# A change to a kernel

A Trainium2 kernel in raw Bass. Each change is traced through the code before it is run; then its result is given, and at the end why.

## The inputs

From the reference program:

~~~python
D_MODEL = 1024
BATCH = 1
SEQ = 512
DEPTH = 1
HEAD_DIM = 64
ROPE_THETA = 10000.0
RMS_EPS = 1e-6
NEG_INF = -1e30
Q_BLOCK = 64
A_HEADS = 8
IDX_HEADS = 8
IDX_DIM = 32
DSA_TOPK_MAX = 256
B_HEADS = 8
B_KV_HEADS = 2
B_GROUP = B_HEADS // B_KV_HEADS
CMP_LEN = 32
CMP_STRIDE = 16
CMP_HIDDEN = 128
SLC_LEN = 64
SLC_TOPN = 16
WINDOW = 512
N_GROUPS = 4
EXPERTS_PER_GROUP = 8
N_EXPERTS = N_GROUPS * EXPERTS_PER_GROUP
TOP_K_INNER = 2
D_EXPERT = 256
MOE_BLOCK = 256
IN_SPLITS = (A_HEADS * HEAD_DIM, HEAD_DIM, HEAD_DIM, IDX_HEADS * IDX_DIM, IDX_DIM, IDX_HEADS,
             B_HEADS * HEAD_DIM, 6 * B_KV_HEADS * HEAD_DIM, 3 * B_HEADS, D_MODEL, D_MODEL)
IN_WIDTH = sum(IN_SPLITS)
SPLIT_POINTS = tuple(int(v) for v in np.cumsum(IN_SPLITS)[:-1])
DEPTH_2 = 2
MIX_WIDTH = D_MODEL
ATT_WIDTH = MIX_WIDTH // 2
FOURIER_WIDTH = MIX_WIDTH - ATT_WIDTH
N_HEADS = 8
HEAD_DIM_2 = ATT_WIDTH // (2 * N_HEADS)
V_HEAD_DIM = 2 * HEAD_DIM_2
N_FGROUPS = 4
Q_BLOCK_2 = 128
def setup_inputs(seed=0):
    out = dict(first_inputs(seed))
    for name, value in second_inputs(seed + 1).items():
        if name != "x":
            out[name + "_2"] = value
    return out
def setup_inputs(seed=0):
    import zlib
    import numpy as np
    out = dict(_drawn_inputs(seed))
    spreads = {}
    factors = {'pe_k': 8.0,
     'b_group': 8.0,
     'b_expert': 8.0,
     'norm_final': 2.699,
     'ln_in_g_2': 5.126,
     'ln_in_b_2': 3.022,
     'subln_g_2': 38.45,
     'b_f_2': 34.529,
     'ln1_g_2': 3.953,
     'ln1_b_2': 3.587,
     'ln2_g_2': 3.871,
     'ln2_b_2': 10.131}
    for name, (base, spread) in spreads.items():
        noise = np.random.default_rng([zlib.crc32(name.encode()), seed]).standard_normal(out[name].shape)
        drawn = base * np.exp(spread * noise) if base else spread * noise
        out[name] = jnp.asarray(drawn.astype(out[name].dtype))
    for name, factor in factors.items():
        out[name] = (out[name] * factor).astype(out[name].dtype)
    return out
~~~

## The kernel

This version passes the check below. Parts that the changes do not touch are left out, as marked.

~~~python
from contextlib import ExitStack
import math
import numpy as np
import concourse.bass as bass
from concourse import mybir
F32 = mybir.dt.float32
F32R = mybir.dt.float32r
I32 = mybir.dt.int32
U32 = mybir.dt.uint32
ALU = mybir.AluOpType
ACT = mybir.ActivationFunctionType
AX = mybir.AxisListType.X
P = 128
# ... lines 14 to 26 left out
RAW = 4
HL = 3
QA, KA, VA, QI, KI, WI, QB, KVB, GB = 0, 512, 576, 640, 896, 928, 936, 1448, 2216
LINE, LINE_AT = 512, 64
class Memory:
# ... lines 32 to 35 left out
        self.pos = 0
    def place(self, dt, *dims):
# ... lines 38 to 53 left out
    def f(self, *dims):
        return self.place(F32, *dims)
    def r(self, *dims):
        return self.place(F32R, *dims)
class Chain:
    def __init__(self, e, sem, n=0):
        self.e, self.sem, self.n = e, sem, n
    def wait(self, back=0):
        if self.n > back:
            self.e.wait_ge(self.sem, self.n - back)
    def inc(self, inst):
        inst.then_inc(self.sem, 1)
# ... lines 66 to 76 stand in the diff
        for c in cols:
            for k in range(0, kt, ks):
                chunks.append((v[:, k:k + ks, c:c + cw], ks, cw))
                if k + 2 * ks <= kt:
                    twins[len(chunks) - 1] = v[:, k:k + 2 * ks, c:c + cw]
    add("proj", io["w_in"], 8, 2, range(0, 2240, 448), 448)
    add("gates", io["w_in"], 8, 4, range(2240, 4288, 256), 256)
    for c in range(0, 1024, 256):
        add("branch", io["w_br_a"], 4, 4, [c], 256)
        add("branch", io["w_br_b"], 4, 4, [c], 256)
    add("wout", io["w_out"], 8, 2, (0, 512), 512)
    for x in range(NEXP + 1):
        if x < NEXP:
            add(f"up{x}", io["w_gate_up"][x], 8, 2, [0], 512, "(p k) n -> p k n")
        if x > 0:
            add(f"down{x - 1}", io["w_down"][x - 1], 2, 1, [0], 1024, "(p k) n -> p k n")
    for l in range(2):
        for n, c in enumerate((0, 512, 1024, 256, 768, 1280, 1536, 1792)):
            add(f"mix{l}", io["w_in_2"][l], 8, 4, [c], 256)
        add(f"dft{l}", io["c_dft"], 4, 2, [0], 512)
        wo = io["w_o_2"][l].rearrange("(k p) n -> p k n", p=P)
        at[f"wo{l}"] = len(chunks)
        for c in (0, 512):
            for k in (4, 6, 0, 2):
                chunks.append((wo[:, k:k + 2, c:c + 512], 2, 512))
        at[f"gu{l}"] = len(chunks)
        for f in range(0, 2816, 256):
            add("_", io["w_gu_2"][l], 8, 4, [f], 256)
# ... lines 105 to 135 stand in the diff
            held[c] = i
            place.append((c, cells[0], 16 * landed[cells[0]]))
            i += 1
    return loads, place, landed
def halves_places(n, apart, whole):
    place, before, last, r = [], [], {}, 0
    for i in range(n):
        if i in whole:
            place.append(None)
            before.append(None)
            continue
        s = HL if i in apart else r % HL
        r += i not in apart
        place.append(s)
        before.append(last.get(s))
        last[s] = i
    return place, before
def build_program(nc, io):
    with ExitStack() as ctx:
        sems = {}
        goes_on = {
# ... lines 157 to 173 left out
            "ff_s": ("tk", 99), "ff_u": ("rq_v", 0), "ff_h": ("cv", 10), "ff_l": ("ve0", 0),
        }
        products = [("pj", 15), ("gt", 8), ("mg", 8), ("wout", 6)]
        for l in range(2):
            products += [(f"fh{l}", 1), (f"k{l}", 1), (f"wo{l}", 6), (f"fg{l}", 1), (f"dn{l}", 1)]
        for i, (name, _) in enumerate(products):
            goes_on["mm_" + name] = ("mm", sum(n for _, n in products[:i]))
        goes_on.update({"mm_gate1": ("mm_gate0", 10), "mm_up1": ("mm_up0", 11), "res_dn0": ("res_wo0", 8), "res_wo1": ("res_wo0", 26),
                        "res_dn1": ("res_wo0", 34)})
        met = {}
        def sem(name):
            name = goes_on.get(name, (name,))[0]
            if name not in sems:
                sems[name] = ctx.enter_context(nc.semaphore("s_" + name))
            return sems[name]
        def at(name, n=0):
            return sem(name), goes_on.get(name, (name, 0))[1] + n
        M = Memory(nc)
        ti = M.place(I32, 96)
        bank = [ctx.enter_context(nc.psum_tensor(f"b{i}", [P, 512], F32)) for i in range(8)]
# ... lines 194 to 209 stand in the diff
        ident = M.f(P)
        zeros = M.f(256)
        mneg = M.f(4)
        eps = M.f(4)
        raw2 = [M.f(2, 1024) for _ in range(2)]
        raw = [x[:, i, :] for x in raw2 for i in range(2)]
        DUP = [M.f(512) for _ in range(2)]
        ring0 = M.pos
        whi = [M.r(1024) for _ in range(HL)]
        wlo = [M.r(1024) for _ in range(HL)]
        FX = M.pos
        PJ = M.f(4, 2240)
# ... lines 222 to 227 left out
        BD = M.f(2, 2, 128)
# ... lines 229 to 242 left out
        M.pos = HT1
# ... lines 244 to 265 left out
        M.pos = KQ
        KS = [M.f(512) for _ in range(3)]
        QS = [M.f(512) for _ in range(2)]
        M.pos = HT1
        QS.append(M.f(512))
        sm = M.f(3, 8)
        M.pos = TM1
# ... lines 273 to 277 left out
        M.pos = OAB
        OA = (M.r(4, 512), M.r(4, 512))
        OB = (M.r(4, 512), M.r(4, 512))
        M.pos = FX
# ... lines 282 to 287 left out
        M.pos = X1E
# ... lines 289 to 292 left out
        M.pos = X1E
        XTO = [(M.r(8, 128), M.r(8, 128)) for _ in range(2)]
        ATO = (M.r(2, 128), M.r(2, 128))
        M.pos = XN0
# ... lines 297 to 301 left out
        M.pos = HT0
# ... lines 303 to 308 left out
        M.pos = HT0 + 3072
# ... lines 310 to 335 left out
        M.pos = OW0
        raw2 += [M.f(2, 1024) for _ in range(3)] + late2[0:3]
        gains = M.f(2, 1024)
        assert M.pos <= M.size
        M.pos = ring0
        raw2 += [M.f(2, 1024) for _ in range(3)] + late2[3:7] + [gains]
        assert M.pos <= FX
        raw += [x[:, i, :] for x in raw2[2:] for i in range(2)]
        M.pos = M.size - 3072
        gF, gL, bL = M.f(1024), M.f(1024), M.f(1024)
        M.pos = X1E
# ... lines 347 to 352 left out
        lamb = M.f(8)
        LPm = M.f(4, 32)
        subg = M.f(4)
# ... lines 356 to 364 stand in the diff
        M.pos = LAY
        CThi, CTlo = M.r(8, 512), M.r(8, 512)
        QT, KT = (CThi[:, 0:4, :], CTlo[:, 0:4, :]), (CThi[:, 4:8, :], CTlo[:, 4:8, :])
# ... lines 368 to 371 left out
        EE0 = M.pos
# ... lines 373 to 378 left out
        UU0 = M.pos
# ... lines 380 to 383 left out
        M.pos = PT0
        c1, wf = M.f(256), M.f(512)
        M.pos = EE0 + 2048
        C1s, wfR = (M.r(256), M.r(256)), (M.r(512), M.r(512))
        M.pos = EE0
        gO, bO = M.f(1024), M.f(1024)
# ... lines 390 to 400 stand in the diff
        SA = M.f(11, 256)
        assert M.pos <= M.size
        M.pos = XS
        whi.append(M.r(1024))
        wlo.append(M.r(1024))
        EV = DUP
        Hs = X1
        def meet(e):
            met[e] = met.get(e, 0) + 4
            e.drain().then_inc(sem("meet"), 1)
            e.wait_ge(sem("meet"), met[e])
        def view(x, i):
            _, a, b = chunks[i]
            return x[:, 0:a * b].rearrange("p (a b) -> p a b", a=a)
        def flat(x, i):
            return x[:, 0:chunks[i][1] * chunks[i][2]]
        def load_chunks(e, first, end):
# ... lines 418 to 431 stand in the diff
                    e.wait_ge(*at("w_lo", halved_by(before)))
                elif RING <= cells[0] < GAINS:
                    e.wait_ge(*at("w_used", CH["up0"]))
                elif GATED <= cells[0] < RING:
                    e.wait_ge(*at("mg_v", 40))
                elif cells[0] >= TAIL:
                    e.wait_ge(*at("w_used", CH["wout"]))
                if len(cells) == 1:
                    e.dma_start(view(raw[cells[0]], i), chunks[i][0]).then_inc(sem(f"w_raw{cells[0]}"), 16)
                else:
# ... lines 442 to 476 stand in the diff
                i = halved["hi"]
# ... lines 478 to 489 stand in the diff
                halved["lo"] += 1
# ... lines 491 to 497 stand in the diff
        def landed_chunk(e, i):
            cell, of, n_landed = RX[i]
            e.wait_ge(*at(f"w_raw{of}", n_landed))
            return view(raw[cell], i)
# ... lines 502 to 505 left out
        def gemm_tail(e, name, units, xhi, xlo, banks, behind):
            w = []
            for t in range(NT):
                sl = slice(t * P, t * P + P)
                for n, (i, ks) in enumerate(units):
                    if t == 0:
                        w.append(chunk(e, i))
                    hi, lo = w[n]
                    for kk, k in enumerate(ks):
                        end = n == len(units) - 1 and kk == len(ks) - 1
                        m = mm3(e, bank[banks[t]][:, :], xhi[:, k, sl], xlo[:, k, sl], hi[:, kk, :], lo[:, kk, :], False, end)
                    if t == 3:
                        m.then_inc(sem("w_used"), 1)
# ... lines 519 to 521 left out
        def gemm_tok(e, name, c0, xhi, xlo, kt, width, banks, free, after=None, tail=0, behind=None, head=0):
            for j in range(len(banks)):
                last = tail if j == len(banks) - 1 else 0
                for s in range(0 if j else head, kt // 2 - last):
# ... lines 526 to 536 left out
                    m.then_inc(sem("w_used"), 1)
# ... lines 538 to 542 left out
        def tok_done(e, name, c0, kt, j, t):
            if t < 3:
                e.wait_ge(*at("mm_" + name, 3 * j + t + 1))
            else:
                e.wait_ge(*at("w_used", c0 + (j + 1) * (kt // 2)))
        def gemm_feat(e, name, c0, xhi, xlo, kt, bs, free, after=None):
            for s in range(kt // 4):
# ... lines 550 to 559 left out
                m.then_inc(sem("w_used"), 1)
                if after:
                    after(e, s)
        def feat_halves(e, name, c0, xhi, xlo, bs, u, amid):
# ... lines 564 to 579 left out
            m.then_inc(sem("w_used"), 2)
# ... lines 581 to 588 left out
        def turn_act(e, u, t, hi, banks):
            for g in range(2):
                pv = bank[banks[2 * (t % 2) + g]][:, :].rearrange("p (k n) -> p k n", k=4)
                e.wait_ge(*at("tr_pe", 8 * u + 2 * t + g + 1))
                e.activation(hi[:, 4 * g:4 * g + 4, t * P:t * P + P], pv, ACT.Copy).then_inc(sem("tr_hi"), 1)
        def turn_dve(e, u, t, hi, lo, banks):
            for g in range(2):
# ... lines 596 to 598 left out
                e.tensor_tensor(l, pv, fr(h), ALU.subtract).then_inc(sem("tr_lo"), 1)
# ... lines 600 to 602 left out
        def gained_act(e, n, t, hi, banks):
# ... lines 604 to 609 left out
            if t == 3:
                e.wait_ge(*at("tr_v", 6 * n + 6))
                e.activation(hi[:, 0:4, t * P:t * P + P], EV[0].rearrange("p (k n) -> p k n", k=4), ACT.Copy).then_inc(sem("tr_hi"), 1)
# ... lines 613 to 624 left out
        def gained_lo(e, n, t, hi, lo):
            for g in ((0, 1) if t < 3 else (1, 0)):
# ... lines 627 to 633 left out
                e.tensor_tensor(l, EV[g].rearrange("p (k n) -> p k n", k=4), fr(h), ALU.subtract).then_inc(sem("tr_lo"), 1)
        def settle(e, n, t, g, b):
# ... lines 636 to 638 left out
            e.tensor_tensor(Hs[:, t, :], Hs[:, t, :], b, ALU.add).then_inc(sem("ln_ov"), 1)
# ... lines 640 to 679 left out
        def ln_offset_dve(e, u, t, b):
            e.wait_ge(*at("ln_ga", 4 * u + t + 1))
            e.tensor_tensor(Hs[:, t, 384:1024], Hs[:, t, 384:1024], b[:, 384:1024], ALU.add).then_inc(sem("ln_ov"), 1)
# ... lines 683 to 710 left out
        def turns(e, n, banks):
# ... lines 712 to 776 left out
        def tensor_norm1(e):
            e.wait_ge(*at("const", 8))
            w = []
            def first_products(t):
                e.wait_ge(*at("tr_lo", 2 * t + 2))
                sl = slice(t * P, t * P + P)
                for s in range(HEAD):
# ... lines 784 to 789 left out
                    if t == 3:
                        m.then_inc(sem("w_used"), 1)
# ... lines 792 to 797 left out
        PJB = [B03, B47, B03, B47, B47]
# ... lines 799 to 802 left out
        def proj_out(e, j, t):
            dst, src = PJ[:, t, 448 * j:448 * j + 448], bank[PJB[j][t]][:, 0:448]
# ... lines 805 to 903 left out
        WA = [AC[:, q, 0:(q + 2) * P] for q in range(3)]
        WB = [TM[:, q, 0:(q + 2) * P] for q in range(3)]
        def vector_topk(e, r):
            src, dst = (WA, WB) if r % 2 == 0 else (WB, WA)
# ... lines 908 to 980 left out
        def scalar_second(e, s):
            e.wait_ge(*at("cp_w2", 2 * s + 2))
            e.wait_ge(*at("sc0", 4))
            for kvh in range(2):
                for h in range(2 if s == 0 else 4):
                    if s == 0:
                        r = slice(64 * h, 64 * h + 64)
                        out, src = kcT[r, kvh, 32 * h:32 * h + 31], bank[2][r, 32 * kvh:32 * kvh + 31]
                    else:
                        out, src = BD[32 * h:32 * h + 31, kvh, h // 2, 64 * (h % 2):64 * (h % 2) + 64], bank[2][0:31, 64 * kvh:64 * kvh + 64]
# ... lines 991 to 1241 left out
        place = {(k, n): p for p, (k, n, _) in enumerate(preps)}
# ... lines 1243 to 1282 left out
        def att_pv(e, k):
            b, qt, w, x = att_tile(k)
            _, kv, pr, first, last, cmp_, _ = branches[b]
# ... lines 1286 to 1528 left out
        def gained(e, j, t):
            h = slice(64 * j, 64 * j + 64)
            view = lambda x: x.rearrange("q (p k) -> q p k", k=8)[:, h, :]
# ... lines 1532 to 1822 left out
        def tensor_experts(e):
# ... lines 1824 to 1833 left out
            def gate_up(c, s):
# ... lines 1835 to 1845 left out
                m.then_inc(sem("w_used"), 1)
            def turn(c):
# ... lines 1848 to 1856 left out
            def down(c):
# ... lines 1858 to 1863 left out
                for f in range(2):
# ... lines 1865 to 1868 left out
                    m.then_inc(sem("w_used"), 1)
# ... lines 1870 to 1885 left out
        def scalar_experts(e):
            def tokens(c):
# ... lines 1888 to 1890 left out
                if c >= 2:
                    e.wait_ge(*at("w_used", CH[f"up{c - 2}"] + 4))
                e.activation(XT[i], pv, ACT.Copy).then_inc(sem("mo_th"), 1)
            tokens(0)
            for c in range(NEXP + 1):
                if c > 0:
                    e.wait_ge(*at("mo_at", c))
                    if c >= 3:
                        e.wait_ge(*at("w_used", CH[f"down{c - 3}"] + 2))
                    e.activation(AT[(c - 1) % 2], bank[6][:, 0:2 * CAP].rearrange("p (k n) -> p k n", k=2), ACT.Copy).then_inc(sem("mo_ah"), 1)
                if c < NEXP:
                    i = c % 2
                    e.wait_ge(*at("w_used", CH[f"up{c}"] + 4))
# ... lines 1904 to 1908 left out
                if c > 0:
                    d, i = c - 1, (c - 1) % 2
                    e.wait_ge(*at("w_used", CH[f"down{d}"] + 2))
                    if d >= 2:
                        e.wait_ge(*at(f"ys{i}", 16 * (d // 2)))
                    for h in range(2):
                        e.activation(YS[i][0:CAP, 512 * h:512 * h + 512], bank[2 + i][CAP * h:CAP * h + CAP, :], ACT.Copy).then_inc(sem("mo_y"), 1)
            e.wait_ge(*at("w_used", CH["mix0"]))
# ... lines 1917 to 2005 left out
        def scalar_over(e, j):
            for g in range(2):
                e.wait_ge(*at("ov_tt", 2 * j + g + 1))
                e.activation(XTO[j % 2][0][:, 4 * g:4 * g + 4, :], bank[4 + g][:, :].rearrange("p (k n) -> p k n", k=4), ACT.Copy).then_inc(sem("ov_th"), 1)
            for s in range(6):
# ... lines 2011 to 2013 left out
                e.activation(OWR[s % 2][0], OW[s % 2], ACT.Copy).then_inc(sem("ov_wh"), 1)
                if s == 3:
# ... lines 2016 to 2018 left out
                    e.activation(ATO[0], bank[6][:, 0:256].rearrange("p (k n) -> p k n", k=2), ACT.Copy).then_inc(sem("ov_ah"), 1)
            c = NEXP + j
            e.wait_ge(*at("ov_mm", 6 * j + 6))
            for n in range(2):
                e.activation(YS[0][:, 512 * n:512 * n + 512], bank[2 + n][:, :], ACT.Copy, scale=TBW[:, c:c + 1]).then_inc(sem("ov_y"), 1)
        def vector_over(e, j):
            for g in range(2):
                h, l = [x[:, 4 * g:4 * g + 4, :] for x in XTO[j % 2]]
                e.wait_ge(*at("ov_th", 2 * j + g + 1))
                e.tensor_tensor(l, bank[4 + g][:, :].rearrange("p (k n) -> p k n", k=4), fr(h), ALU.subtract).then_inc(sem("ov_tl"), 1)
            for s in range(6):
                e.wait_ge(*at("ov_wh", 6 * j + s + 1))
                e.tensor_tensor(OWR[s % 2][1], OW[s % 2], fr(OWR[s % 2][0]), ALU.subtract).then_inc(sem("ov_wl"), 1)
                if s == 3:
# ... lines 2033 to 2035 left out
                    e.tensor_tensor(ATO[1], bank[6][:, 0:256].rearrange("p (k n) -> p k n", k=2), fr(ATO[0]), ALU.subtract).then_inc(sem("ov_al"), 1)
        def gpsimd_over(e, j):
# ... lines 2038 to 2046 left out
                                             bass.IndirectOffsetOnAxis(OIi[:, j, k:k + 1].bitcast(U32), 0)).then_inc(sem(f"ov_w{s % 2}"), 16)
                else:
                    e.indirect_dma_start(OW[s % 2].rearrange("p a b -> p (a b)"), None, wd_rows,
                                         bass.IndirectOffsetOnAxis(OIi[:, j, 4 + s:5 + s].bitcast(U32), 0)).then_inc(sem(f"ov_w{s % 2}"), 16)
# ... lines 2051 to 2057 stand in the diff
            e.dma_start(bL, io["ln_in_b_2"].partition_broadcast(P)).then_inc(sem("gL"), 16)
        def sync_final(e):
            e.wait_ge(*at("over", 1))
            added_up(e)
            for t in range(NT):
                e.dma_start(YA[2 * t + 1], Y2[S + t * P:S + t * P + P, :]).then_inc(sem(f"ya{2 * t + 1}"), 16)
        def tensor_final(e):
            def turn(t):
                e.wait_ge(*at("ln_ap", t + 1))
                turn_pe(e, 2, t, X1[:, t, :], B03)
            for t in range(NT):
                turn(t)
            feat_halves(e, "fh0", CH["mix0"], NHhi, NHlo, (4, 5), 2, no_wait)
# ... lines 2071 to 2162 left out
        def job_done(e, l, j):
            if j in by_used:
                e.wait_ge(*at("w_used", CH[f"mix{l}"] + by_used[j]))
# ... lines 2166 to 2172 left out
        def bank_free(e, l, j, s):
# ... lines 2174 to 2177 left out
            else:
                before = [k for k in order[:order.index(j)] if jbank[k] == 7]
# ... lines 2180 to 2183 left out
        def block_job(e, l, j, halfway):
            kind, n = j[0], int(j[1])
            first = n % 2 == 0
            c0 = CH[f"mix{l}"] + BLK[f"{kind}{n - n % 2}"]
            o = lb(l)[jbank[j]]
            for tt in range(2 if kind == "V" else 1):
                for s in range(2):
# ... lines 2191 to 2201 left out
                    if not first and s == 0 and (kind != "V" or tt == 1):
                        m.then_inc(sem("w_used"), 1)
            return m
        def tensor_job(e, l, j, s=0, halfway=no_wait):
            kind, n = j[0], int(j[1])
# ... lines 2207 to 2236 left out
            if j in by_used:
                m.then_inc(sem("w_used"), 2 if kind == "D" else 1)
            else:
                m.then_inc(sem("jb_mm"), 1)
        def scalar_job(e, l, j):
            kind, n = j[0], int(j[1])
# ... lines 2243 to 2253 left out
            elif kind == "U":
                e.activation(UC[0][:, n, :], o[:, 0:2], ACT.Copy).then_inc(sem("uc_h"), 1)
# ... lines 2256 to 2263 left out
        def vector_job(e, l, j):
            kind, n = j[0], int(j[1])
# ... lines 2266 to 2293 left out
        def sums(p):
# ... lines 2295 to 2360 left out
        def q0_done(e, l, x):
            if x == 0:
                e.wait_ge(*at(f"mm_fh{l}", 1))
            elif x == 1:
                e.wait_ge(*at("w_used", CH[f"mix{l}"] + 2))
# ... lines 2366 to 2369 left out
        def scalar_mixer(e, l):
# ... lines 2371 to 2394 left out
            for s in range(NST + 3):
# ... lines 2396 to 2398 left out
                if 11 <= s < 15:
                    g = s - 11
                    e.wait_ge(*at("fold", 4 * (4 * l + g) + 4))
                    e.activation(UF[0][:, g, :], UU[:, g, :], ACT.Copy).then_inc(sem("uf_h"), 1)
# ... lines 2403 to 2421 left out
        def scalar_turn_p(e, l, k):
            e.wait_ge(*at("m_t", 2 * (NST * l + k) + 1))
            turned_free(e, l, k)
            e.activation(*turned(l, k, 0), ACT.Copy).then_inc(sem("m_h"), 1)
        def scalar_out(e, l, p):
# ... lines 2427 to 2429 left out
            e.activation(OO[p % 2], lb(l)[6][:, :], ACT.Copy).then_inc(sem("m_o"), 1)
# ... lines 2431 to 2433 left out
        def scalar_normed(e, l, p):
            job_left(e, l, f"B{p}")
            e.activation(CThi[:, p, :], OO[p % 2], ACT.Copy).then_inc(sem("n_h"), 1)
        def vector_normed(e, l, p):
            e.wait_ge(*at("n_h", 4 * l + p + 1))
            e.tensor_tensor(CTlo[:, p, :], OO[p % 2], fr(CThi[:, p, :]), ALU.subtract).then_inc(sem("n_l"), 1)
# ... lines 2440 to 2443 left out
        def vector_mixer(e, l):
# ... lines 2445 to 2458 left out
            for x in range(2):
                e.wait_ge(*at("qk0_h", 4 * l + x + 1))
                e.scalar_tensor_tensor(out=QT[1][:, x, :], in0=lb(l)[4 + x][:, :], scalar=qsc[:, x:x + 1], in1=fr(QT[0][:, x, :]),
                                       op0=ALU.mult, op1=ALU.subtract).then_inc(sem("qk0_l"), 1)
# ... lines 2463 to 2465 left out
            e.tensor_tensor(C1s[1], c1, fr(C1s[0]), ALU.subtract).then_inc(sem("spl"), 2)
            e.wait_ge(*at("spl_h", 2 * l + 2))
            e.tensor_tensor(wfR[1], wf, fr(wfR[0]), ALU.subtract).then_inc(sem("spl"), 2)
# ... lines 2469 to 2472 left out
            for x in range(2, 4):
                e.wait_ge(*at("qk0_h", 4 * l + x + 1))
                e.tensor_tensor(KT[1][:, x - 2, :], lb(l)[4 + x][:, :], fr(KT[0][:, x - 2, :]), ALU.subtract).then_inc(sem("qk0_l"), 1)
            for cs in range(2):
                e.wait_ge(*at("w_h", 2 * l + cs + 1))
                e.tensor_tensor(WC[1][:, cs, :], lb(l)[4 + cs][:, :], fr(WC[0][:, cs, :]), ALU.subtract).then_inc(sem("w_l"), 1)
# ... lines 2479 to 2481 left out
            for s in range(NST + 3):
# ... lines 2483 to 2485 left out
                if 11 <= s < 15:
                    e.wait_ge(*at("uf_h", 4 * l + s - 10))
                    e.tensor_tensor(UF[1][:, s - 11, :], UU[:, s - 11, :], fr(UF[0][:, s - 11, :]), ALU.subtract).then_inc(sem("uf_l"), 1)
# ... lines 2489 to 2504 left out
                if s == 13:
                    e.wait_ge(*at("w_lo", halved_by(c0 + 17)))
# ... lines 2507 to 2524 left out
        def gpsimd_mixer(e, l):
            c0 = CH[f"mix{l}"]
            for s in range(NST):
                if 1 <= s <= 12:
                    i = c0 + 5 + s
                    e.wait_ge(*at("w_hi", halved_by(i)))
                    e.wait_ge(*at("w_lo", halved_by(i) - 1))
                    e.wait_ge(*at("m_s", 4 * (NST * l + s) + 1))
                    e.tensor_tensor(flat(wlo[HX[i]], i), flat(raw[RX[i][0]], i), fr(flat(whi[HX[i]], i)), ALU.subtract).then_inc(sem("w_lo"), 1)
                if 9 <= s < 13:
# ... lines 2535 to 2538 left out
                    e.tensor_tensor(UC[1][:, g, :], u[:, 0:2], fr(UC[0][:, g, :]), ALU.subtract).then_inc(sem("uc_l"), 1)
# ... lines 2540 to 2556 left out
        def tensor_wo(e, l):
            c0 = CH[f"wo{l}"]
            def wo_chunk(n):
# ... lines 2560 to 2572 left out
                m.then_inc(sem("w_used"), 1)
# ... lines 2574 to 2602 left out
        def residual(e, name, c0, kt, j, t, banks):
            d = Hs[:, t, 512 * j:512 * j + 512]
            if j == 0:
                e.wait_ge(*at("ln_ov", 4 * int(name[2]) * 2 + 4 * (name[:2] == "dn") + t + 1))
# ... lines 2607 to 2626 left out
        def tensor_ffn(e, l):
            for i in range(11):
                o, c0 = 4 * ((i + l) % 2), CH[f"gu{l}"] + 4 * i
                def free_gate(e, f, i=i):
                    if i >= 2:
                        e.wait_ge(*at("ff_s", 22 * l + 2 * (i - 2) + f + 1))
                def free_up(e, f, i=i):
                    if i >= 2:
                        e.wait_ge(*at("ff_u", 22 * l + 2 * (i - 2) + f + 1))
# ... lines 2636 to 2643 left out
        def tensor_down(e, l):
# ... lines 2645 to 2650 left out
            def turn(t):
                e.wait_ge(*at("ln_ap", 8 + t + 1))
                turn_pe(e, 4, t, Hs[:, t, :], DOWN_TURN)
            for q in range(7):
                if q == 0:
                    e.wait_ge(*at("ff_u", 22 * l + 20))
                elif q in (2, 4):
                    e.wait_ge(*at("ff_u", 22 * l + 22))
                elif q in (3, 5, 6):
                    e.wait_ge(*at(f"res_dn{l}", {3: 4, 5: 10, 6: 2}[q]))
                for c in range(6):
# ... lines 2662 to 2671 left out
                    m.then_inc(sem("w_used"), 1)
# ... lines 2673 to 2679 left out
            for x in range(2):
                for c in (3, 4, 5):
# ... lines 2682 to 2684 left out
                    if x == 1:
                        m.then_inc(sem("w_used"), 1)
                if x == 0:
                    m.then_inc(sem(f"mm_dn{l}"), 1)
            if l == 0:
                e.wait_ge(*at("res_dn0", 12))
                feat_halves(e, "fh1", CH["mix1"], NHhi, NHlo, (0, 1), 4, lambda f: turn({1: 2, 2: 3}[f]) if f else None)
        def scalar_ffn(e, l):
            for i in range(11):
                o, c0 = 4 * ((i + l) % 2), CH[f"gu{l}"] + 4 * i
                hi_to(e, c0 + 1 + HL)
                for f in range(2):
                    n = 22 * l + 2 * i + f
                    if f == 1:
                        e.wait_ge(*at("w_used", c0 + 2))
# ... lines 2700 to 2703 left out
                    if i >= 1:
                        e.wait_ge(*at("ff_u", n - 1))
                    e.activation(SL[f], bank[o + f][:, :], ACT.Silu).then_inc(sem("ff_s"), 1)
                hi_to(e, min(c0 + 3 + HL, len(chunks)))
                for f in range(2):
# ... lines 2709 to 2715 stand in the diff
        def down_block(q):
            return (None, None, SA, FR[:, 0:11, 0:256], FR[:, 11:22, 0:256], FR[:, 0:11, 256:512], FR[:, 11:22, 256:512])[q]
        def scalar_down(e, l):
            c0 = CH[f"dn{l}"]
            for p in range(42):
                q, c = divmod(p, 6)
                hi_to(e, c0 + p + 1)
                if 1 <= q <= 5 and c >= 3:
                    k0, k1 = DOWN_PARTS[c - 3]
                    e.wait_ge(*at("da_s", 44 * l + 44))
                    e.wait_ge(*at("w_used", c0 + 6 * q))
                    e.activation(DA[(q + 1) % 2][0][:, k0:k1, :], down_block(q + 1)[:, k0:k1, :], ACT.Copy).then_inc(sem("da_hi"), 1)
# ... lines 2728 to 2737 left out
                elif l == 0 and (q, c) == (6, 5):
                    hi_to(e, CH["mix1"] + 1)
                    gained_act(e, 2, 1, NHhi, DOWN_TURN)
            ln_apply(e, 2 + 2 * l, 2)
            if l == 0:
                hi_to(e, CH["mix1"] + 2)
                gained_act(e, 2, 2, NHhi, DOWN_TURN)
            ln_apply(e, 2 + 2 * l, 3)
            if l == 0:
                gained_act(e, 2, 3, NHhi, DOWN_TURN)
                hi_to(e, CH["mix1"] + 4)
        def vector_ffn(e, l):
            for i in range(11):
                o, c0 = 4 * ((i + l) % 2), CH[f"gu{l}"] + 4 * i
                lo_to(e, c0 + 3 + HL)
                for f in range(2):
                    n = 22 * l + 2 * i + f
# ... lines 2755 to 2764 stand in the diff
            d, b = Hs[:, t, 512 * j:512 * j + 512], bank[swapped(l, DOWN_BANKS[q])[t % 2]][:, :]
            if before == 0:
                e.wait_ge(*at("ln_ov", 8 * l + 4 + t + 1))
                e.scalar_tensor_tensor(out=d, in0=d, scalar=ALPHA, in1=b, op0=ALU.mult, op1=op).then_inc(sem(f"res_dn{l}"), 1)
            else:
                e.wait_ge(*at(f"res_dn{l}", before))
# ... lines 2771 to 2781 left out
        def down_sums(e, l, q):
            e.wait_ge(*at("w_used", CH[f"dn{l}"] + 6 * q + 6))
# ... lines 2784 to 2809 left out
        def down_last(e, l, t):
            if t == 2:
                e.wait_ge(*at(f"mm_dn{l}", 1))
            else:
                e.wait_ge(*at("w_used", CH[f"dn{l}"] + 42))
            down_sum(e, l, 6, t, 0, 15 + t, 13 + t, ALU.add)
            down_stats(e, l, t, 0, 15 + t, 5 + 2 * t)
        def vector_down(e, l):
            c0, u = CH[f"dn{l}"], 2 + 2 * l
            for p in range(42):
                q, c = divmod(p, 6)
                lo_to(e, c0 + p + 1)
                if 1 <= q <= 5 and c >= 3:
# ... lines 2823 to 2825 left out
                    e.tensor_tensor(al[:, k0:k1, :], down_block(q + 1)[:, k0:k1, :], fr(ah[:, k0:k1, :]), ALU.subtract).then_inc(sem("da_lo"), 1)
# ... lines 2827 to 2860 left out
        def gpsimd_ffn(e, l):
            for k in range(22):
                j = k % 11
                if k >= 11:
                    c = Chain(e, *at("da_s", 44 * l + 4 * j))
                    a11, a21, a12, a22 = FR[:, j, 0:256], FR[:, j, 256:512], FR[:, k, 0:256], FR[:, k, 256:512]
                    e.wait_ge(*at("ff_u", 22 * l + k + 1))
                    c.inc(e.tensor_tensor(SA[:, j, :], a21, a22, ALU.subtract))
                    c.wait()
                    c.inc(e.tensor_tensor(a21, a11, a21, ALU.subtract))
                    c.wait()
                    c.inc(e.tensor_tensor(a11, SA[:, j, :], a11, ALU.subtract))
                e.wait_ge(*at("ff_h", 22 * l + k + 1))
                if k == 11:
                    e.wait_ge(*at("ln_ov", 8 * l + 8))
                ah, al = DA[k < 11]
                e.tensor_tensor(al[:, j, :], FR[:, k, 0:256], fr(ah[:, j, :]), ALU.subtract).then_inc(sem("ff_l"), 1)
                if k >= 11:
                    e.wait_ge(*at("ff_l", 22 * l + k + 1))
                    c.wait()
                    c.inc(e.tensor_tensor(a12, a12, a11, ALU.add))
# ... lines 2882 to 2897 stand in the diff
                if l == 0:
                    gained_pool(e, 2, t, NHhi)
                else:
                    ln_offset_pool(e, 4, t, bD)
# ... lines 2902 to 2908 left out
        def sync_out(e):
            ov = io["out"].rearrange("(t p) n -> p t n", p=P)
            for t in range(NT):
                e.wait_ge(*at("ln_og", t + 1))
                e.wait_ge(*at("ln_ov", 16 + t + 1))
# ... lines 2914 to 2968 left out
        def sync_program(e):
            sync_norm1(e)
            load_chunks(e, 0, CH["mix0"])
# ... lines 2972 to 2978 stand in the diff
        tensor_program(nc.tensor)
        scalar_program(nc.scalar)
        vector_program(nc.vector)
_INS = ["x", "c_pos", "c_invf", "norm_mix", "w_in", "pe_k", "w1_k", "w2_k", "pe_v", "w1_v", "w2_v", "w_br_a", "w_br_b", "w_out",
        "norm_ffn", "w_group", "b_group", "w_expert", "b_expert", "w_gate_up", "w_down", "norm_final", "ln_in_g_2", "ln_in_b_2",
        "w_in_2", "lam_params_2", "subln_g_2", "w_f_2", "b_f_2", "w_o_2", "ln1_g_2", "ln1_b_2", "w_gu_2", "w_down_2", "ln2_g_2",
# ... lines 2985 to 3018 left out
    io = {n: nc.dram_tensor("in_" + n, a.shape, mybir.dt.from_np(a.dtype), kind="ExternalInput").ap() for n, a in arrays.items()}
# ... lines 3020 to 3023 left out
~~~

## The check

Each version is built for the chip and then run in the instruction-level simulator with its race detector on. The run must end, and the outputs must be finite and agree with the reference within bounds. A version can fail by a data race, a semaphore race, a deadlock, NaN or inf, wrong values, a read of memory that it has not written, or a refusal by the build. The simulator fills memory that was never written with NaN and refuses most reads of bytes that still belong to an earlier tile. The race detector takes semaphore waits and drains, with what follows from them, as order. Queue order serves between TensorE's matmuls and transposes, except in the row-tile case below; on another engine it does not order a compute instruction's write after an earlier compute instruction's read, whatever the distance. It also counts as data races, when nothing orders them, two engines on one PSUM bank and 32-partition quadrant, reads included; two matmuls from different row tiles of one tiling mode into one bank and quadrant; and two Pool instructions in which different Q7 cores both read or both write the same 16 partitions, the cores being counted from each operand's start partition. A wait on an engine's compute instruction covers its earlier compute instructions. Most reads of SBUF or PSUM bytes last written under another tensor's name are refused, padding included.

## Change 1, to the kernel above

~~~diff
--- before.py
+++ after.py
@@ -66,11 +66,10 @@
         self.n += 1
 def fr(ap):
     return ap.bitcast(F32)
-DN_FIRST = ((1, 0), (0, 0), (0, 1), (1, 1), (1, 1), (0, 1), (1, 0))
-DN_KIND = ("raw", "held", "sum", "sum", "raw", "pair", "sum")
-DN_SECOND = {2: (0, 1), 3: (1, 1), 5: (1, 1), 6: (1, 0)}
+DN_FROM = ((1, 0), (0, 0), 0, 1, (1, 1), 2, 3)
+DN_QUADS = ((0, 0), (0, 1), (1, 1), (1, 0))
 def weight_chunks(io):
-    chunks, at, twins, kinds, added = [], {}, {}, {}, {}
+    chunks, at, twins = [], {}, {}
     def add(name, w, kt, ks, cols, cw, rows="(k p) n -> p k n"):
         at.setdefault(name, len(chunks))
         v = w.rearrange(rows, p=P)
@@ -105,31 +104,23 @@
             add("_", io["w_gu_2"][l], 8, 4, [2816 + f], 256)
         wd = io["w_down_2"][l].rearrange("(k p) n -> p k n", p=P)
         at[f"dn{l}"] = len(chunks)
-        for q, (kq, fq) in enumerate(DN_FIRST):
+        for src in DN_FROM:
             for c in range(6):
-                k, n = 11 * kq + 2 * c, min(2, 11 - 2 * c)
-                kinds[len(chunks)] = DN_KIND[q]
-                if q in DN_SECOND:
-                    k2, f2 = DN_SECOND[q]
-                    added[len(chunks)] = wd[:, 11 * k2 + 2 * c:11 * k2 + 2 * c + n, 512 * f2:512 * f2 + 512]
-                chunks.append((wd[:, k:k + n, 512 * fq:512 * fq + 512], n, 512))
-    return chunks, at, twins, kinds, added
+                n = min(2, 11 - 2 * c)
+                if isinstance(src, int):
+                    chunks.append((io["sums"][l][src][:, 2 * c:2 * c + n, :], n, 512))
+                else:
+                    k, f = 11 * src[0] + 2 * c, 512 * src[1]
+                    chunks.append((wd[:, k:k + n, f:f + 512], n, 512))
+    return chunks, at, twins
 SINGLES = [(0,), (1,), (2,), (3,)]
 TAIL, GATED, RING, MERGED, GAINS = 4, 10, 16, 22, 30
 PAIRS = [(4, 5), (6, 7), (8, 9), (30, 31), (10, 11), (12, 13), (14, 15), (0, 1), (2, 3), (16, 17), (18, 19), (20, 21), (22, 23), (24, 25), (26, 27), (28, 29)]
-def raw_places(n, first, end, kinds):
+def raw_places(n, first, end):
     loads, place, held, landed = [], [], {}, {}
-    i = passed = 0
+    i = 0
     while i < n:
-        kind = kinds.get(i, "raw")
-        if kind in ("held", "sum"):
-            if kind == "held":
-                loads.append((i, None, None))
-            place.append(None)
-            i += 1
-            passed += 1
-            continue
-        cells = PAIRS[(i - first) // 2 % len(PAIRS)] if first <= i < end else SINGLES[(i - passed) % RAW]
+        cells = PAIRS[(i - first) // 2 % len(PAIRS)] if first <= i < end else SINGLES[i % RAW]
         loads.append((i, cells, max((held[c] for c in cells if c in held), default=None)))
         landed[cells[0]] = landed.get(cells[0], 0) + 1
         for c in cells:
@@ -194,16 +185,17 @@
         H2 = nc.dram_tensor("s_h2", [S, D], F32).ap()
         GT = nc.dram_tensor("s_gt", [16, P, S], F32).ap()
         Y2 = nc.dram_tensor("s_y2", [2 * S, D], F32).ap()
-        chunks, CH, twins, KIND, ADDED = weight_chunks(io)
+        WS = [[nc.dram_tensor(f"s_ws{l}{n}", [P, 11, 512], F32).ap() for n in range(4)] for l in range(2)]
+        chunks, CH, twins = weight_chunks({**io, "sums": WS})
         WHOLE = range(CH["up0"], CH["mix0"])
-        LOADS, RX, landed = raw_places(len(chunks), CH["up0"], CH["mix0"], KIND)
+        LOADS, RX, landed = raw_places(len(chunks), CH["up0"], CH["mix0"])
         HX, HB = halves_places(len(chunks), (CH["gu0"], CH["mix1"], CH["gu1"]), WHOLE)
         ATT = {"at_s": 96, "at_m": 96, "at_x": 96, "at_r": 48, "at_t": 96, "at_h": 48, "at_l": 48, "at_p": 96}
         for cell, a, m in ((20, "at_s", "m_s"), (22, "at_m", "m_m"), (24, "at_x", "m_x"), (26, "at_r", "m_r"), (18, "at_t", "m_t"), (16, "at_h", "m_h"), (28, "at_l", "m_l"), (30, "at_p", "tr_v")):
             goes_on[f"w_raw{cell}"] = (a, ATT[a])
             goes_on[m] = (a, ATT[a] + 16 * landed[cell])
-        for c, cell in enumerate((4, 6, 8, 10, 12, 14)):
-            goes_on[f"w_held{c}"] = (f"w_raw{cell}", 16 * landed[cell])
+        for name, cell in (("ws_in0", 4), ("ws_in1", 6), ("ws_in2", 8), ("ws_in3", 10), ("ws_add", 12), ("ws_out", 14)):
+            goes_on[name] = (f"w_raw{cell}", 16 * landed[cell])
         def halved_by(i):
             assert i not in WHOLE
             return i + 1 if i < CH["up0"] else i + 1 - len(WHOLE)
@@ -356,9 +348,6 @@
         bfc = M.f(8)
         NHhi, NHlo = M.r(8, 512), M.r(8, 512)
         LAY = M.pos
-        M.pos = LAY - 8192
-        WH = [M.f(8, 512) for _ in range(2)]
-        assert M.pos == LAY
         st3 = small[:, 0:16]
         YA = [M.f(1024) for _ in range(8)]
         scr3 = M.f(1024)
@@ -390,11 +379,17 @@
         M.pos = LAY
         FR = M.f(22, 512)
         DA = [None, (M.r(11, 256), M.r(11, 256))]
+        DA0 = M.pos
         DA[0] = (M.r(11, 256), M.r(11, 256))
         XS = M.pos
         SL = [M.f(512) for _ in range(2)]
-        M.pos = XS
-        WT = M.f(6, 256)
+        WA4 = []
+        for pos, end in ((DA0, EE0), (EE0 + 2048, XS), (EE0 + 3072, XS), (XS + 1024, UU0)):
+            M.pos = pos
+            WA4.append(M.f(2, 512))
+            assert M.pos <= end
+        M.pos = EE0
+        WA1 = [M.f(1, 512) for _ in range(4)]
         M.pos = UU0
         gD, bD = M.f(1024), M.f(1024)
         M.pos = UU0
@@ -418,14 +413,6 @@
             for i, cells, before in LOADS:
                 if not first <= i < end:
                     continue
-                if cells is None:
-                    l, c = (0 if i < CH["dn1"] else 1), down_at(i)[1]
-                    e.wait_ge(*at("w_used", CH[f"dn{l}"]))
-                    if c >= 4:
-                        e.wait_ge(*at("ff_u", 22 * l + 22))
-                    for kk in range(chunks[i][1]):
-                        e.dma_start(held_rows(c, kk), halves_of(chunks[i][0], kk)).then_inc(sem(f"w_held{c}"), 16)
-                    continue
                 if before in WHOLE:
                     e.wait_ge(*at("w_used", before + 1))
                 elif before is not None:
@@ -442,35 +429,53 @@
                     _, a, b = chunks[i]
                     d = raw2[cells[0] // 2].rearrange("p a b -> p (a b)").rearrange("p (a b) -> p a b", a=2 * a)
                     e.dma_start(d, twins[i]).then_inc(sem(f"w_raw{cells[0]}"), 16)
-        def down_at(i):
-            return divmod(i - CH["dn0"] if i < CH["mix1"] else i - CH["dn1"], 6)
-        def held_chunk(c):
-            if c < 4:
-                return WH[c // 2][:, 4 * (c % 2):4 * (c % 2) + 4, 256:512]
-            return WT[:, 4 * (c - 4):min(4 * (c - 4) + 4, 6), :]
-        def held_rows(c, kk):
-            return held_chunk(c)[:, 2 * kk:2 * kk + 2, :]
-        def halves_of(w, kk):
-            return w[:, kk, :].rearrange("p (h n) -> p h n", h=2)
-        def held_in(i):
-            l, (q, c) = (0 if i < CH["dn1"] else 1), down_at(i)
-            n = chunks[i][1]
-            if q == 1:
-                return at(f"w_held{c}", 16 * n * (l + 1))
-            return at(f"w_sum{c}", 16 * ((3 * n + 1) * l + (n if q == 2 else 2 * n if q == 3 else 3 * n + 1)))
-        def source(i):
-            if RX[i] is None:
-                return held_chunk(down_at(i)[1])
-            return flat(raw[RX[i][0]], i)
-        def split(x, i):
-            x = flat(x, i)
-            return x.rearrange("p (r n) -> p r n", n=256) if RX[i] is None else x
-        def source_in(e, i):
-            if RX[i] is None or i in ADDED:
-                e.wait_ge(*held_in(i))
+        def sum_rows(g):
+            return WA1 if g == 5 else WA4
+        def sums_before(l, g, n=0):
+            return 24 * l + 4 * g + n
+        def load_quads(e, l, g):
+            wd = io["w_down_2"][l].rearrange("(k p) n -> p k n", p=P)
+            n = min(2, 11 - 2 * g)
+            if g == 0:
+                e.wait_ge(*at("w_used", CH[f"gu{l}"] + 1))
+                e.wait_ge(*at("ff_s", 22 * l + 1))
+            elif g == 5:
+                e.wait_ge(*at("ln_ov", 8 * l + 8))
             else:
-                cell, of, n_landed = RX[i]
-                e.wait_ge(*at(f"w_raw{of}", n_landed))
+                e.wait_ge(*at("ws_out", 16 * sums_before(l, g)))
+            for x, (kq, fq) in enumerate(DN_QUADS):
+                k, f = 11 * kq + 2 * g, 512 * fq
+                e.dma_start(sum_rows(g)[x], wd[:, k:k + n, f:f + 512]).then_inc(sem(f"ws_in{x}"), 16)
+        def store_sums(e, l, g):
+            n = min(2, 11 - 2 * g)
+            for turn, x in enumerate((0, 1, 2, 3)):
+                e.wait_ge(*at("ws_add", sums_before(l, g, turn + 1)))
+                e.dma_start(WS[l][(0, 2, 1, 3)[x]][:, 2 * g:2 * g + n, :], sum_rows(g)[x]).then_inc(sem("ws_out"), 16)
+        def add_quads(e, l, g, turns):
+            for turn in turns:
+                out, other = ((0, 1), (1, 2), (2, 0), (3, 2))[turn]
+                for x in (out, other):
+                    e.wait_ge(*at(f"ws_in{x}", 16 * (6 * l + g + 1)))
+                if turn:
+                    e.wait_ge(*at("ws_add", sums_before(l, g, turn)))
+                a, b = sum_rows(g)[out], sum_rows(g)[other]
+                e.tensor_tensor(a, a, b, ALU.add).then_inc(sem("ws_add"), 1)
+        def load_layer(e, l, first):
+            gu, dn = CH[f"gu{l}"], CH[f"dn{l}"]
+            for g in range(5):
+                i = gu + 4 * g + 8
+                load_chunks(e, first, i)
+                load_quads(e, l, g)
+                if g == 4:
+                    load_quads(e, l, 5)
+                load_chunks(e, i, i + 2)
+                store_sums(e, l, g)
+                if g == 4:
+                    store_sums(e, l, 5)
+                first = i + 2
+            load_chunks(e, first, dn + 12)
+            e.wait_ge(*at("ws_out", 16 * 24 * (l + 1)))
+            load_chunks(e, dn + 12, dn + 42)
         halved = {"hi": 0, "lo": 0}
         def hi_to(e, n):
             while halved["hi"] < n:
@@ -478,12 +483,11 @@
                 halved["hi"] += 1
                 if i in WHOLE:
                     continue
-                source_in(e, i)
+                cell, of, n_landed = RX[i]
+                e.wait_ge(*at(f"w_raw{of}", n_landed))
                 if HB[i] is not None:
                     e.wait_ge(*at("w_used", HB[i] + 1))
-                if i == CH["mix1"]:
-                    e.wait_ge(*at("w_lo", halved_by(i - 1)))
-                e.activation(split(whi[HX[i]], i), source(i), ACT.Copy).then_inc(sem("w_hi"), 1)
+                e.activation(flat(whi[HX[i]], i), flat(raw[cell], i), ACT.Copy).then_inc(sem("w_hi"), 1)
         def lo_to(e, n):
             while halved["lo"] < n:
                 i = halved["lo"]
@@ -491,7 +495,7 @@
                 if i in WHOLE:
                     continue
                 e.wait_ge(*at("w_hi", halved_by(i)))
-                e.tensor_tensor(split(wlo[HX[i]], i), source(i), fr(split(whi[HX[i]], i)), ALU.subtract).then_inc(sem("w_lo"), 1)
+                e.tensor_tensor(flat(wlo[HX[i]], i), flat(raw[RX[i][0]], i), fr(flat(whi[HX[i]], i)), ALU.subtract).then_inc(sem("w_lo"), 1)
         def chunk(e, i):
             e.wait_ge(*at("w_lo", halved_by(i)))
             return view(whi[HX[i]], i), view(wlo[HX[i]], i)
@@ -2051,7 +2055,7 @@
             e.wait_ge(*at("ov_y", 2 * j + 2))
             e.indirect_dma_start(Y2, table(1, P, c), YS[0][:, :], None, bounds_check=2 * S - 1, oob_is_err=False).then_inc(sem("ov_out"), 16)
         def sync_gains(e):
-            last = max(i for i, cells, _ in LOADS if cells and cells[0] in (TAIL + 4, GAINS))
+            last = max(i for i, cells, _ in LOADS if cells[0] in (TAIL + 4, GAINS))
             e.wait_ge(*at("w_used", last + 2))
             e.dma_start(gF, io["norm_final"].partition_broadcast(P)).then_inc(sem("gF"), 16)
             e.dma_start(gL, io["ln_in_g_2"].partition_broadcast(P)).then_inc(sem("gL"), 16)
@@ -2709,7 +2713,7 @@
                     k = 2 * i + f
                     e.wait_ge(*at("ff_u", 22 * l + k + 1))
                     if k == 11:
-                        e.wait_ge(*at("ln_ov", 8 * l + 8))
+                        e.wait_ge(*at("ws_out", 16 * 24 * (l + 1)))
                     e.activation(DA[k < 11][0][:, k % 11, :], FR[:, k, 0:256], ACT.Copy).then_inc(sem("ff_h"), 1)
             scalar_down(e, l)
             meet(e)
@@ -2755,10 +2759,16 @@
                     e.wait_ge(*(at(f"mm_up{l}", i + 1) if f == 0 else at("w_used", c0 + 4)))
                     e.wait_ge(*at("ff_s", n + 1))
                     e.tensor_tensor(FR[:, 2 * i + f, :], bank[o + 2 + f][:, :], SL[f], ALU.mult).then_inc(sem("ff_u"), 1)
+                    if f == 0 and i < 5:
+                        add_quads(e, l, i, (0, 1))
                 if i < 4:
                     if i == 0:
                         e.wait_ge(*at("gO", 32 * (l + 1)))
                     settle(e, 1 + 2 * l, i, gO, bO)
+                if i < 5:
+                    add_quads(e, l, i, (2, 3))
+                if i == 4:
+                    add_quads(e, l, 5, (0, 1, 2, 3))
             vector_down(e, l)
             meet(e)
         def down_sum(e, l, q, t, j, n, before, op):
@@ -2882,16 +2892,7 @@
             gpsimd_down(e, l)
             meet(e)
         def gpsimd_down(e, l):
-            c0, u = CH[f"dn{l}"], 2 + 2 * l
-            for q, before in ((2, 1), (3, 2), (6, 3)):
-                for c in range(6):
-                    e.wait_ge(*at("w_lo", halved_by(c0 + 6 * before + c)))
-                    for kk in range(chunks[c0 + 6 * q + c][1]):
-                        e.dma_start(held_rows(c, kk), halves_of(ADDED[c0 + 6 * q + c], kk), accum_op=ALU.add).then_inc(sem(f"w_sum{c}"), 16)
-            for c in range(6):
-                cell, of, n_landed = RX[c0 + 30 + c]
-                e.wait_ge(*at(f"w_raw{of}", n_landed))
-                e.dma_start(view(raw[cell], c0 + 30 + c), ADDED[c0 + 30 + c], accum_op=ALU.add).then_inc(sem(f"w_sum{c}"), 16)
+            u = 2 + 2 * l
             ln_root(e, u, 0)
             ln_root(e, u, 1)
             for t in (0, 1):
@@ -2972,7 +2973,8 @@
             sync_gains(e)
             load_chunks(e, CH["mix0"], CH["mix0"] + RAW)
             sync_final(e)
-            load_chunks(e, CH["mix0"] + RAW, len(chunks))
+            load_layer(e, 0, CH["mix0"] + RAW)
+            load_layer(e, 1, CH["mix1"])
             sync_out(e)
         sync_program(nc.sync)
         gpsimd_program(nc.gpsimd)
~~~

### Trace

1. The hunks in order:
- DN tables: `DN_FROM` and `DN_QUADS` replace the kind tables.
- `weight_chunks`: down chunks of blocks 2, 3, 5 and 6 now come from DRAM sums.
- `raw_places`: every chunk gets a raw cell.
- Scratch: `WS`, eight DRAM tensors. `ws_in0..3`, `ws_add`, `ws_out` continue `w_raw4, 6, 8, 10, 12, 14`.
- `WH` goes; `WT` is replaced by `WA4` (four [2,512]) and `WA1` (four [1,512]).
- `load_chunks`: the held branch goes. New functions are `sum_rows`, `sums_before`, `load_quads`, `store_sums`, `add_quads`, `load_layer`.
- `hi_to`/`lo_to`: plain raw sources; the special `mix1` wait goes.
- `sync_gains`: filter only.
- `scalar_ffn`: the k = 11 wait becomes `ws_out`.
- `vector_ffn`: adds are interleaved.
- `gpsimd_down`: accumulating DMAs go.
- `sync_program`: two `load_layer` calls.

2. Are the sums right? Quadrants 0..3 are (0,0), (0,1), (1,1), (1,0). Turn 0: q0 = 00+01. Turn 1: q1 = 01+11. Turn 2: q2 = 11+00+01. Turn 3: q3 = 10+(11+00+01). `(0, 2, 1, 3)[x]` stores them as sums 0, 2, 1, 3. `DN_FROM` gives block 2 sum 0, block 3 sum 1, block 5 sum 2, block 6 sum 3. The old list had (0,0)+(0,1), then +(1,1), the pair (0,1)+(1,1), then +(1,0). They match. Group 5 has n = 1, and `WA1` is [1,512].

3. Does any add overwrite data still wanted? Turn 1 writes q1, which turn 0 read; turn 1 waits `ws_add` for turn 0. Turn 2 writes q2, read by turn 1, and waits. Store of q0 only reads while turn 2 reads q0. Store x waits `sums_before + x + 1`, and the turn order (outputs 0, 1, 2, 3) agrees. Closed.

4. Space: the parts have asserts against EE0, XS and UU0. `DA[1]` lies before DA0. `DA[k < 11]` is `DA[1]` for k < 11, so only k ≥ 11 touches the area of `WA4[0..2]` and `WA1`. Scalar waits `ws_out` 384(l+1) at k = 11, and GpSimd follows through `ff_h`. Both uses are ordered.

5. `WA4[3]` starts at XS+1024, which is also the fourth `wlo`. It holds the first gu chunk's low half. Group 0 waits `w_used` CH[gu]+1, after TensorE has read it. `SL` ends at XS+1024. The next user is the `mix1` chunk: its `w_hi` follows scalar's `ws_out` wait, and vector waits that `w_hi`. This also closes the removed `mix1` wait, since no weight copy at XS is read late any more.

6. `WA1` lies at EE0, over `gO` and `bO`. Their last reads are in `settle` for t = 3, which gives `ln_ov` 8l+8. `load_quads(l, 5)` waits exactly that. No data race there.

7. Deadlock? For group g, sync loads chunks to gu+4g+8; chunk 4g+7 needs chunk 4g+3 halved. Vector's `lo_to(c0 + 3 + HL)` at trip g halves through 4g+5, so that holds before the mid-trip adds. Chunks 4g+8 and 4g+9 need 4g+4 and 4g+5, halved in the same call. Stores then need turn 4 at the trip's end, with no wait on sync beyond `ws_in`. Scalar's k = 11 falls in trip 5, after trip 4's adds; sync reaches `store_sums(5)` without it. No cycle.

8. Is DRAM written before it is read? Block 2 starts at dn+12, and `e.wait_ge(*at("ws_out", 16 * 24 * (l + 1)))` stands before it. Six groups × four stores = 24. The full count is awaited, so all have landed. Layer 1 starts only after this wait, so its stores do not blend into the 384.

9. `ws_in{x}` counts: the vector wait is `16 * (6 * l + g + 1)`: 16, 32, 48, 64, 80 and 96 in layer 0. For g = 1..4, `load_quads` first waits `ws_out` 64g, which is every store of the earlier groups, hence every add and every landed quadrant. So at g = 3 no other DMA on `ws_in0` is in flight when 64 is awaited. Closed for groups 0..4 against earlier ones.

10. Group 5 is different. `load_layer` at g = 4 has `load_quads(e, l, 4)` directly followed by `load_quads(e, l, 5)`, and the latter waits only `ln_ov` 8l+8. Does that wait imply that group 4's quadrants landed? `ln_ov` 8 is incremented by `settle` in vector trip i = 3. Group 4's load waits `ws_out` 256, whose last store waits turn 4 of group 3, issued after that `settle`. So `ln_ov` 8 is already met when group 4 is issued, and the wait orders nothing after group 4's DMAs.

11. Consequence: on `ws_in0` the group 4 DMA carries the count from 64 towards 80 and the group 5 DMA adds another 16, with both in flight. In trip i = 4, `add_quads(e, l, 4, (0, 1))` waits `ws_in0` ≥ 80 and `ws_in1` ≥ 80. Either DMA's increments can fill these. Does issue on one queue order them? The Trainium skill's DMA page says completion is not FIFO per issuing engine, and that two DMAs in flight sharing one semaphore can let the wait pass before the earlier one has fully landed.

12. Could another edge separate them? Group 5 is issued before `store_sums(e, l, 4)`, so no wait on group 4's adds precedes it. Vector's other waits in trip 4 say nothing of these DMAs. The destinations differ (`WA4` against `WA1`), so no buffer dependency helps. The shared semaphore is unprotected for all four x, in both layers (at l = 1 the value is 16·11 = 176).

13. The `ws_out` total also has several DMAs in flight, but its waits are only for all issued stores: 64, 128, 192, 256, 384. No intermediate value is awaited while later stores are out. `ws_add` comes from vector alone. These stay sound.

14. Forecast: arithmetic, space, DRAM order and progress hold. The fault is the `ws_in{x}` wait for group 4 while group 5's loads on the same semaphore are in flight. It follows from the order of issue on every schedule. Its secondary effect would be a read of `WA4` not ordered after its load, but the named defect is a wait that different increments can meet. A semaphore race is expected.

Verdict before the run: it fails with a semaphore race (chance of passing: 12 in 100).

### Result

The version failed with a semaphore race.

~~~text
SemaphoreRace: DVE (I-21310) waits for semaphore $109 s_w_raw4 >= 176, which can be met by SP (I-737) (incremented it to 176) and also by SP (I-742) (incremented it to 192): on hardware the wait may pass after either.
~~~

## Trying a fix

Steps 10 to 12 found this. The message's 176 on `s_w_raw4` is layer 0's `ws_in0` at 80 above its start of 96; I-737 is group 4's load, I-742, reaching 192, group 5's. Group 5's loads must follow group 4's adds, as `store_sums(e, l, 4)` ensures.

~~~diff
--- before.py
+++ after.py
@@ -467,9 +467,8 @@
                 load_chunks(e, first, i)
                 load_quads(e, l, g)
-                if g == 4:
-                    load_quads(e, l, 5)
                 load_chunks(e, i, i + 2)
                 store_sums(e, l, g)
                 if g == 4:
+                    load_quads(e, l, 5)
                     store_sums(e, l, 5)
                 first = i + 2
~~~

`store_sums(e, l, 4)` waits `ws_add` for all four turns, each issued after its `ws_in{x}` waits, so group 5's increments come after those waits for every x and both layers. Counts stay the same. The new risk is a cycle: group 4's adds need only loads already issued, and group 5's adds come after them, so none appears. What remains is a hidden fault in space shared with left-out lines. Chance of passing: 77 in 100.

The patched version passed the check.

The pass confirms that group 5's loads no longer mix with group 4's counts in the simulator, and that the earlier progress is not blocked; the patched version was not run on a chip. The patch cures the fault. It gives up the overlap of group 5's loads with group 4's loads and adds. The "must" above is too strict: group 5's loads could also be issued once sync has itself waited for group 4's `ws_in{x}` counts, or use semaphores of their own; neither was tested here.

## Why change 1 failed

By the Trainium skill's DMA page a DMA adds its 16 in parts, so with two in flight on one semaphore a wait can pass before the first has landed. That page reports stale reads on trn2; a chip could add stale quadrants here, though this kernel was not run on one. Before the change each `c` had its own `w_held{c}`, and `held_in` awaited all `n` of a layer's loads on it.

The trace in hindsight. The forecast was right. Step 10 decided it, and steps 11 and 12 ruled out the other edges. The trace counted relative to `ws_in0`, while the message counts absolutely. The 176 in step 12 is layer 1's relative count, so the equal number is a coincidence: it would need a base of 0, but `PAIRS` starts with cell 4, which lands at least once. The base of 96 is taken from the message, as 176 less layer 0's 80; `NEXP`, which sets how often cell 4 lands, stands in a line left out. The patched version's pass supports steps 4 to 8 and 13 in the simulator: space, buffer reuse, progress, DRAM order and the `ws_out` counts. The unordered read of `WA4` named in step 14 goes with the same patch, since group 5's loads can no longer help to meet group 4's waits.

To carry over. When a change issues two batches of DMAs on one semaphore, check for each intermediate count awaited that the next batch is ordered after that wait, or after the increments that the wait counts; a wait already satisfied before the first batch does not separate them.
